# A change to a kernel

A Trainium2 kernel in raw Bass. Each change is traced through the code before it is run; then its result is given, and at the end why.

## The inputs

From the reference program:

~~~python
D_MODEL = 1024
BATCH = 1
SEQ = 1024
DEPTH = 1
ATT_HEADS = 8
HEAD_DIM = 64
D_ATT = ATT_HEADS * HEAD_DIM
Q_BLOCK = 128
ATT_SCALE = HEAD_DIM ** -0.5
FORGET_BIAS_MEAN = 2.0
D_CONV = 256
CONV_WIDTH = 31
POOL_WINDOWS = (2, 4, 8, 16)
N_POOL = len(POOL_WINDOWS)
POOL_GROUP = 64
D_POOL = N_POOL * POOL_GROUP
D_MIX = D_ATT + D_CONV + D_POOL
D_IN = 3 * D_ATT + ATT_HEADS + 2 * D_CONV + D_POOL
D_FF = 2816
FFN_CONV_WIDTH = 3
EPS = 1e-6
NEG = -1e30
DA_HEADS = 4
DA_QK = DA_HEADS * 2 * HEAD_DIM
DA_V = DA_HEADS * 2 * HEAD_DIM
NA_HEADS = 8
NA_W = NA_HEADS * HEAD_DIM
GRID_W = 64
NA_ROWS = 8
NA_COLS = 16
D_FF_2 = int(math.ceil(8 * D_MODEL / 3 / 256) * 256)
IN_COLS = 2 * DA_QK + DA_V + 3 * NA_W + 2 * D_MODEL
NEG_2 = -1e30
_drawn_inputs = setup_inputs
def setup_inputs(seed=0):
    out = dict(first_inputs(seed))
    for name, value in second_inputs(seed + 1).items():
        if name != "x":
            out[name + "_2"] = value
    return out
def setup_inputs(seed=0):
    import zlib
    import numpy as np
    out = dict(_drawn_inputs(seed))
    spreads = {}
    factors = {'norm1_g': 2.802,
     'q_norm_g': 8.0,
     'k_norm_g': 8.0,
     'conv_ln_g': 12.213,
     'conv_ln_b': 11.513,
     'norm2_g': 3.092,
     'lambda_q1_2': 8.0,
     'subln_w_2': 23.155,
     'rpb_2': 25.915,
     'post_mix_w_2': 19.899,
     'pre_ffn_w_2': 13.922,
     'post_ffn_w_2': 27.422,
     'conv_dw_b': 4.28}
    for name, (base, spread) in spreads.items():
        noise = np.random.default_rng([zlib.crc32(name.encode()), seed]).standard_normal(out[name].shape)
        drawn = base * np.exp(spread * noise) if base else spread * noise
        out[name] = __import__('jax').numpy.asarray(drawn.astype(out[name].dtype))
    for name, factor in factors.items():
        out[name] = (out[name] * factor).astype(out[name].dtype)
    return out
~~~

## The kernel

This version passes the check below. Parts that the changes do not touch are left out, as marked.

~~~python
from collections import namedtuple
from contextlib import ExitStack
import numpy as np
import concourse.bass as bass
from concourse import mybir
F32 = mybir.dt.float32
F32R = mybir.dt.float32r
ALU = mybir.AluOpType
ACT = mybir.ActivationFunctionType
P = 128
NTOK = 1024
NT = 8
# ... lines 13 to 18 left out
TOP = 229344
# ... lines 20 to 31 left out
def f32(ap):
    return ap.bitcast(F32)
# ... lines 34 to 44 left out
def weight_tiles():
# ... lines 46 to 61 left out
    t += [("wb", n, 512) for n in range(NT)]
# ... lines 63 to 72 left out
TILE = {(name, key): s for s, (name, key, _) in enumerate(TILES)}
# ... lines 74 to 90 left out
def low_engines():
    count = {"d": 0, "p": 0}
    g0, wb0 = TILE["w2in", ("g", 0)], TILE["wb", 0]
    for s in range(len(TILES)):
        on = "p" if 1 <= s <= TILE["wout", 0] or g0 < s <= wb0 else "d"
# ... lines 96 to 98 left out
SEMAPHORES = """
    aev apo bev bh bl bqs brc brn brv brw bsph bspl bsq bst bvt cc cuc cum dcst dcum dev dg0 dg1 dinv dld0 dld1
    dld2 dld3 dnck0 dnck1 dpl0 dpl1 dqs0 dqs1 dsp0 dsp1 dsp2 dsp3 dstk0 dstk1 dstk2 dsum dtab0 dtab1 dum dx2
    dya0 dya1 dyw0 dyw1 ex fad fga fgz fmu foD foP fsc fy g2a g2s gem gh gl gtc gtm gts hlh hll hp idr kone lae
    lam lnc2 lnm lnq lnrc lnrow lnsq lnst lnt lny mhl mtr mx mxh mxl nm nrb nrc nrow nsq nst pa ph pl po ps pt
    pta ptd pv pwh pwl pwo qmr qn qrc qrow qsq qsqrt qst raw0 raw1 sc sig step tad tap tex tpv tr tsc tyc ucn
    ucv uev uh ul umul usl vone vt wba wbe wbh wbl wev wh wlD wlP wsm wya x3a x3h x3l x3m xacc xh xl xs ya yn
# ... lines 106 to 111 left out
    def then_inc(self, sem, n=1):
        self.ins.then_inc(sem, n)
        self.queue.counted(sem, n)
class Queue:
    def __init__(self, e):
        self.e, self.met, self.count, self.own = e, {}, {}, None
    def wait_ge(self, sem, n):
        if n > 0 and self.met.get(id(sem), 0) < n:
            self.met[id(sem)] = n
            self.e.wait_ge(sem, n)
# ... lines 122 to 127 left out
    def act(self, out, in_, func, **kw):
        return Issued(self, self.e.activation(out, in_, func, **kw))
    def tt(self, out, a, b, op):
        return Issued(self, self.e.tensor_tensor(out, a, b, op))
# ... lines 132 to 169 left out
class Program:
    def __init__(self, nc, io, ctx):
        self.nc, self.io, self.S = nc, io, Sems(*[ctx.enter_context(nc.semaphore("s_" + n)) for n in SEMAPHORES])
# ... lines 173 to 185 left out
        self.Ah = [self.AH[:, k, :] for k in range(NT)]
        self.Al = [self.AL[:, k, :] for k in range(NT)]
# ... lines 188 to 254 left out
        self.GH = [self.UH1[:, k, :] for k in range(NU)] + self.Ah[6:8]
        self.GL = [self.UL1[:, k, :] for k in range(NU)] + self.Al[6:8]
# ... lines 257 to 277 left out
        last = Area(nc, tab_lo, TOP)
        mid = Area(nc, va_lo, pt_hi)
        self.tabS = [last.get("tabS", [P, 1664]), mid.get("tabS", [P, 1664])]
        self.mcN = last.get("mc", [P, 128], F32R)
# ... lines 282 to 295 left out
        self.MH = w.get("MH", [P, NT, NTOK], F32R)
        self.ML = w.get("ML", [P, NT, NTOK], F32R)
        mark = w.at
        w.at = lo + 76 * 1024
        self.ga = [w.get("ga", [P, NTOK]) for _ in range(8)]
# ... lines 301 to 332 left out
    def w_low(self, q, s):
        w = TILES[s][2]
        q.wait_ge(self.S.wh, s + 1)
        q.tt(self.wl[:, s % 2, 0:w], self.raw[:, s % 2, 0:w], f32(self.wh[:, s % 2, 0:w]), ALU.subtract).then_inc(
# ... lines 337 to 340 left out
    def half_product(self, q, s, hi, lo, nk, half, b, m=P, ready=None, ks=None, first=True, last=True):
        h, l = self.w_ready(q, s)
        out, c = self.bank(b)[0:m, :], HALF[half]
        ks = list(range(nk)) if ks is None else ks
        for k in ks:
            if ready:
                ready(k)
            ws = slice(k * m, k * m + m)
            q.mm(out, h[:, ws], hi[k][:, c], first and k == ks[0], False)
            q.mm(out, h[:, ws], lo[k][:, c], False, False)
            t = q.mm(out, l[:, ws], hi[k][:, c], False, last and k == ks[-1])
        if last:
            t.then_inc(self.S.gem)
            assert q.count[id(self.S.gem)] == GEM[s, half if (s, half) in GEM else 0]
    def product(self, q, s, hi, lo, nk, pr, m=P, ready=None, ks=None):
        for half in range(2):
            self.half_product(q, s, hi, lo, nk, half, 2 * pr + half, m, ready, ks)
# ... lines 358 to 452 left out
    def pe_a(self, q):
        S = self.S
        q.wait_ge(S.dcst, 32)
        def win(name, m=P):
            self.a_free(q, name)
            self.product(q, self.a_tile(name), self.Ah, self.Al, 8, self.a_pair(name), m, lambda k: q.wait_ge(S.xl, k + 1))
# ... lines 459 to 512 left out
        for kc in range(4):
            self.value_part(q, 0, kc, (self.Ah, self.Al), 0, free0, TILE["wv", (0, kc)])
        for kc in range(4):
# ... lines 516 to 540 left out
            self.value_part(q, 1, kc, (self.Ah, self.Al), 4, free1, TILE["wv", (1, kc)],
# ... lines 542 to 544 left out
        for n in range(2):
# ... lines 546 to 550 left out
            self.product(q, TILE["pw", n], [x[0][:, :] for x in self.HL1], [x[1][:, :] for x in self.HL1], 2, n)
    def act_a(self, q):
        S = self.S
# ... lines 554 to 556 left out
        for k in range(NT):
            x = self.xin[k % 3][:, :]
            q.wait_ge(self.dld(k % 3), 16 * (k // 3 + 1))
            q.act(self.Ah[k], x, ACT.Copy, scale=self.V("g1", k)).then_inc(S.xh)
# ... lines 561 to 670 left out
        for n in range(2):
            q.wait_ge(S.gem, GEM_END[wv + 7])
            q.act(self.Ah[6 + n], self.pout[n][:, :], ACT.Copy).then_inc(S.mxh)
        for n in range(2):
# ... lines 675 to 679 left out
            q.act(self.Ah[4 + n], self.cacc[n][:, :], ACT.Copy).then_inc(S.mxh)
    def dve_a(self, q):
        S = self.S
        q.wait_ge(S.dcst, 32)
        for k in range(NT):
            x = self.xin[k % 3][:, :]
            q.wait_ge(S.xh, k + 1)
            q.stt(self.Al[k], x, self.V("g1", k), f32(self.Ah[k]), ALU.mult, ALU.subtract).then_inc(S.xl)
# ... lines 688 to 694 left out
        q.tt(self.pwl[:, :], self.pwr[:, :], f32(self.pwh[:, :]), ALU.subtract).then_inc(S.pwl)
# ... lines 696 to 731 left out
        def pool_tile(i):
# ... lines 733 to 744 left out
            for b, p0, p1 in ((v, 0, 64), (u, 64, 128)):
# ... lines 746 to 749 left out
                q.stt(self.T1[i][p0:p1, :], b[p0:p1, 16:], self.cst[p0:p1, C_IW + i:C_IW + i + 1],
                      self.T1[2][p0:p1, :], ALU.mult, ALU.subtract).then_inc(S.pt)
        def low(b, n, src):
            q.wait_ge(S.hlh, n)
            q.tt(self.HL1[b][1][:, :], src, f32(self.HL1[b][0][:, :]), ALU.subtract).then_inc(S.hll)
        def first(n):
# ... lines 756 to 777 left out
        first(0)
# ... lines 779 to 789 left out
        first(1)
        second(0)
        taps(self.TAPS["k0"], 31)
        first(2)
# ... lines 794 to 797 left out
        first(3)
        taps(self.TAPS["k1"], 62)
        for n in range(4, 8):
            first(n)
# ... lines 802 to 823 left out
        for n in range(4):
# ... lines 825 to 827 left out
            q.tt(self.Al[t], src[:, :], f32(self.Ah[t]), ALU.subtract).then_inc(S.mxl)
# ... lines 829 to 831 left out
        S = self.S
# ... lines 833 to 844 left out
        after = {7: [0], 8: [1], 9: [2], 12: [3], 13: [4], 14: [5], 15: [6, 7]}
# ... lines 846 to 857 left out
        S = self.S
# ... lines 859 to 887 left out
        S = self.S
# ... lines 889 to 905 left out
        S = self.S
# ... lines 907 to 911 left out
        S = self.S
# ... lines 913 to 919 left out
    def max_halves(self, q, h):
        S = self.S
# ... lines 922 to 927 left out
        q.tt(self.mc[:, 96:104], m, f32(self.mc[:, 64:72]), ALU.subtract).then_inc(S.mhl)
    def max_rows(self, q, h):
        S = self.S
# ... lines 931 to 937 left out
    def pe_att1(self, q):
        S = self.S
        def step(n):
            h, kb = n // 8, self.KB1[n % 8]
            qt, kh, kl, qm = self.stk1[h % 3]
            ks = slice(kb * 128, kb * 128 + 128)
# ... lines 944 to 947 left out
            for c in range(kb // 4, 2):
                at = slice(max(kb * 128, c * 512), c * 512 + 512)
                out = self.pair(n % 2)[:, at]
                q.mm(out, kh[:, ks], qt[:, at], True, False)
                i = q.mm(out, kl[:, ks], qm[:, at], False, c > kb // 4)
                if c == kb // 4:
                    i = q.mm(self.pair(n % 2)[:, ks], self.maskR[:, :], self.idR[:, :], False, True)
# ... lines 955 to 977 left out
    def act_att1(self, q):
        S = self.S
# ... lines 980 to 986 left out
        def taken(h):
            q.wait_ge(S.tpv, 8 * h + 8)
            q.wait_ge(S.mxl, 2)
# ... lines 990 to 993 left out
        def high(tl):
            q.wait_ge(S.yn, 2 * tl + 2)
            q.act(self.Ah[tl], self.YT1[:, :], ACT.Copy).then_inc(S.mxh)
# ... lines 997 to 1006 left out
    def dve_att1(self, q):
        S = self.S
# ... lines 1009 to 1013 left out
        def share(h):
            a = 64 * (h % 2)
            q.wait_ge(S.dinv, 32 * h + 32)
            q.wait_ge(S.tyc, h + 1)
            q.wait_ge(S.mxl, 4 + h // 2)
            q.tt(self.YT1[a:a + 64, :], self.YS[h % 2][a:a + 64, :], self.RBc[a:a + 64, :], ALU.mult).then_inc(S.yn)
        def mixed(tl):
            q.wait_ge(S.mxh, 5 + tl)
            q.tt(self.Al[tl], self.YT1[:, :], f32(self.Ah[tl]), ALU.subtract).then_inc(S.mxl)
        for n in range(64):
            h, s = n // 8, n % 8
            for u in self.units_at(n):
                self.maxes(q, u)
            if s == 2 and h >= 2:
                share(h - 2)
            if n >= 28 and n % 16 == 12:
                mixed((n - 28) // 16)
            if s == 5:
                if h < 7:
                    self.max_halves(q, h + 1)
                if h:
                    inverse(h - 1)
            if s == 6 and h < 7:
                self.max_rows(q, h + 1)
        self.w_low(q, TILE["wout", 1])
        share(6)
        inverse(7)
        share(7)
        mixed(3)
    def pool_att1(self, q):
        S = self.S
        q.wait_ge(S.gem, GEM_END[TILE["pw", 1]])
        q.memset(f32(self.stk1[2][2][:, :]), 1.0).then_inc(S.kone)
        for h in range(8):
            a = 64 * (h % 2)
            row = 64 - h % 2
            q.wait_ge(S.tyc, h + 1)
            q.dma(self.io["s_sum"][h:h + 1, :], self.YS[h % 2][row:row + 1, :]).then_inc(S.dsum, 16)
            q.wait_ge(S.dsum, 32 * h + 16)
            q.wait_ge(S.yrc, h)
            q.wait_ge(S.mxl, 4)
            q.dma(self.scol8[:, 0:8], self.io["s_sum"][h:h + 1, :].rearrange("o (p c) -> (o p) c", c=8)).then_inc(S.dsum, 16)
            q.wait_ge(S.yrc, h + 1)
            q.wait_ge(S.dinv, 32 * h)
            q.dma(self.io["s_inv"][h:h + 1, :].rearrange("o (p c) -> (o p) c", c=8), self.scol8[:, 8:16]).then_inc(S.dinv, 16)
            q.wait_ge(S.dinv, 32 * h + 16)
            q.wait_ge(S.yn, h - 1)
            q.dma(self.RBc[a:a + 64, :], self.io["s_inv"][h:h + 1, :].to_broadcast([64, NTOK])).then_inc(S.dinv, 16)
    def att1_head(self, q, h):
        S = self.S
        q.wait_ge(S.dcum, 16)
        q.wait_ge(S.mx, 8 * (h - 1))
        q.dma(self.nck[h % 2][:, :], self.io["s_cum"][h:h + 1, :].to_broadcast([P, NTOK])).then_inc(
            (S.dnck0, S.dnck1)[h % 2], 16)
        q.wait_ge(S.dpl0, 32 * (h // 2 + 1))
        q.wait_ge(S.dpl1, 32 * (h // 2 + 1))
        q.wait_ge(S.kone, min(h, 2) + 1)
        if h == 2:
            q.wait_ge(S.mxl, 4)
        q.wait_ge(S.tsc, 8 * (h - 2))
        q.wait_ge(S.sc, 8 * (h - 2))
        qt, kh, kl, qm = self.stk1[h % 3]
        sem = (S.dstk0, S.dstk1, S.dstk2)[h % 3]
        t, r = h // 2, 64 * (h % 2)
        rr = slice(r, r + 64)
        q.dma(qt[0:64, :], self.io["s_q"][t, 0, rr, :]).then_inc(sem, 16)
        q.dma(qt[64:128, :], self.io["s_q"][t, 1, rr, :]).then_inc(sem, 16)
        q.dma(kh[0:64, :], self.io["s_k"][t, 0, rr, :]).then_inc(sem, 16)
        q.dma(kh[64:128, :], self.io["s_k"][t, 0, rr, :]).then_inc(sem, 16)
        q.dma(kl[0:64, :], self.io["s_k"][t, 1, rr, :]).then_inc(sem, 16)
        q.dma(qm[0:64, :], self.io["s_q"][t, 0, rr, :]).then_inc(sem, 16)
    def sp_att1(self, q):
        for h in range(2, 8):
            self.att1_head(q, h)
    def pe_out1(self, q):
        S = self.S
        s = TILE["wout", 0]
        order = [6, 7, 4, 5, 0, 1, 2, 3]
        def ready(k):
            q.wait_ge(S.mxl, order.index(k) + 1)
# ... lines 1094 to 1103 stand in the diff
    def act_out1(self, q):
        S = self.S
        s = TILE["wout", 0]
        def into(n):
            q.act(self.GH[n], self.XR[:, n, :], ACT.Copy, scale=self.V("g2", n)).then_inc(S.gh)
        for n in range(NT):
            if n:
                self.w_high(q, s + n + 1)
            q.wait_ge(S.wev, n + 1)
            if n < 6:
                into(n)
            if n == 0:
                q.act(self.acc2[:, :], self.XR[:, n, :], ACT.Square).then_inc(S.g2s)
            else:
                q.wait_ge(S.g2a, n - 2)
                q.act(self.sq2[n % 2][:, :], self.XR[:, n, :], ACT.Square).then_inc(S.g2s)
        q.wait_ge(S.gem, GEM_END[s + 7])
        into(6)
        into(7)
    def dve_out1(self, q):
        S = self.S
        s = TILE["wout", 0]
        def into(n):
            q.wait_ge(S.gh, n + 1)
            q.stt(self.GL[n], self.XR[:, n, :], self.V("g2", n), f32(self.GH[n]), ALU.mult, ALU.subtract).then_inc(S.gl)
        for n in range(NT):
            if n:
                self.w_low(q, s + n + 1)
            q.wait_ge(S.gem, GEM[s + n, 1])
            q.wait_ge(self.dld(n % 2), 48 + 16 * (n // 2 + 1))
            q.tt(self.XR[:, n, :], self.pair(n % 2), self.xin2[n % 2][:, :], ALU.add).then_inc(S.wev)
            if n < 6:
                into(n)
            if n == 7:
                q.wait_ge(S.g2s, 8)
                q.wait_ge(S.g2a, 6)
                q.tt(self.acc2[:, :], self.acc2[:, :], self.sq2[1][:, :], ALU.add).then_inc(S.g2a)
        into(6)
        into(7)
    def pool_out1(self, q):
        S = self.S
        for n in range(1, 7):
            q.wait_ge(S.g2s, n + 1)
            q.wait_ge(S.g2a, n - 1)
            q.tt(self.acc2[:, :], self.acc2[:, :], self.sq2[n % 2][:, :], ALU.add).then_inc(S.g2a)
    def sp_out1(self, q):
        S = self.S
        for n in range(NT):
            q.wait_ge(S.mxl, 8)
            q.wait_ge(S.wev, n - 1)
            q.dma(self.xin2[n % 2][:, :], self.io["xT"][n, :, :]).then_inc(self.dld(n % 2), 16)
            self.w_load(q, TILE["wout", 3] + n)
    STEPS1 = [(part, i) for kind, i in ffn_order() for part in
              (("g", "v") if kind == "up" else [("d", n) for n in range(NT)])]
    CHUNK = [c for c, (j0, j1) in enumerate(CH) for _ in range(j0, j1)]
    @staticmethod
    def f_tile(name, step, names):
        part, i = step
        return TILE[names[0], (part, i)] if isinstance(part, str) else TILE[names[1], (i, part[1])]
    def f1_tile(self, step):
        return self.f_tile(None, step, ("up", "down"))
    def f1_evac(self, x):
        ups = sum(isinstance(p, str) for p, _ in self.STEPS1[:x + 1])
        if isinstance(self.STEPS1[x][0], str):
            return self.S.uev, ups
        return self.S.dev, x + 1 - ups
    def u_slot_free(self, q, j, name, first):
        q.wait_ge(self.S.gem, GEM_END[TILE[name, (self.CHUNK[j - 6], 7)]] if j >= 6 else first)
    def pe_ff1(self, q):
        S = self.S
        for x, step in enumerate(self.STEPS1):
            part, i = step
            if x < 2:
                q.wait_ge(S.wev, 7 + x)
            else:
                q.wait_ge(*self.f1_evac(x - 2))
            s = self.f1_tile(step)
            if isinstance(part, str):
                self.product(q, s, self.GH, self.GL, 8, x % 2, P, lambda k: q.wait_ge(S.gl, k + 1))
            else:
                j0, j1 = CH[i]
                self.product(q, s, [self.Ah[j % NU] for j in range(j0, j1)], [self.Al[j % NU] for j in range(j0, j1)],
# ... lines 1186 to 1190 left out
    def act_ff1(self, q):
        S = self.S
        def evac(x):
# ... lines 1194 to 1204 left out
            elif part == "v":
# ... lines 1206 to 1211 left out
                q.act(self.Ah[i % NU], self.cv1[1][:, :], ACT.Copy).then_inc(S.uh)
# ... lines 1213 to 1222 left out
        def into(n):
            a = ORDER2[n]
            q.wait_ge(S.gem, GEM_END[TILE["up", ("v", 21)]] if a > 3 else GEM_END[TILE["down", (4, 7)]])
            q.act(self.Ah[a], self.XR[:, n, :], ACT.Copy, scale=self.V("pre", n)).then_inc(S.ph)
# ... lines 1227 to 1233 left out
    def dve_ff1(self, q):
        S = self.S
# ... lines 1236 to 1250 left out
        def into(n):
            a = ORDER2[n]
            q.wait_ge(S.ph, n + 1)
            q.stt(self.Al[a], self.XR[:, n, :], self.V("pre", n), f32(self.Ah[a]), ALU.mult, ALU.subtract).then_inc(S.pl)
        def evac(x):
# ... lines 1256 to 1260 left out
            elif part == "v":
# ... lines 1262 to 1267 left out
                q.tt(self.Al[i % NU], cv, f32(self.Ah[i % NU]), ALU.subtract).then_inc(S.ul)
# ... lines 1269 to 1288 left out
        S = self.S
# ... lines 1290 to 1303 left out
    def pe_proj2(self, q):
        S = self.S
        Bh, Bl = [self.Ah[a] for a in ORDER2], [self.Al[a] for a in ORDER2]
        for n, key in enumerate(self.PROJ2):
# ... lines 1308 to 1310 left out
            self.product(q, TILE["w2in", key], Bh, Bl, 8, n % 2, P, lambda k: q.wait_ge(S.pl, k + 1))
# ... lines 1312 to 1323 left out
        S = self.S
# ... lines 1325 to 1350 left out
    def dve_proj2(self, q):
        S = self.S
        for n, key in enumerate(self.PROJ2):
# ... lines 1354 to 1364 left out
            q.tt(self.HL2[b][1][:, :], self.T2[b][:, :], f32(self.HL2[b][0][:, :]), ALU.subtract).then_inc(S.bl)
# ... lines 1366 to 1377 left out
        q.tt(self.lt[:, 4:5], self.lt[:, 3:4], self.lt[:, 2:3], ALU.subtract).then_inc(S.lam)
# ... lines 1379 to 1381 left out
        S = self.S
# ... lines 1383 to 1389 left out
        S = self.S
# ... lines 1391 to 1402 left out
    def gate_steps(self, q, u, k0, k1):
        S = self.S
        n, half = u // 2, u % 2
# ... lines 1406 to 1409 left out
        for k in range(k0, k1):
            ws, a = slice(k * P, k * P + P), ORDER2[k]
            q.mm(self.bank(7), h[:, ws], self.Ah[a][:, HALF[half]], k == 0, False)
            q.mm(self.bank(7), h[:, ws], self.Al[a][:, HALF[half]], False, False)
            i = q.mm(self.bank(7), l[:, ws], self.Ah[a][:, HALF[half]], False, k == 7)
# ... lines 1415 to 1418 left out
        S = self.S
# ... lines 1420 to 1454 left out
        S = self.S
# ... lines 1456 to 1496 left out
        S = self.S
# ... lines 1498 to 1535 left out
        S = self.S
# ... lines 1537 to 1553 left out
        S = self.S
# ... lines 1555 to 1610 left out
        S = self.S
# ... lines 1612 to 1623 left out
        S = self.S
        q.wait_ge((S.dstk0, S.dstk1, S.dstk2)[h % 3], (576, 576, 384)[h % 3] + 96 * (h // 3) + (64 if part == 1 else 96))
    def na_km(self, q, h):
        S = self.S
# ... lines 1628 to 1639 left out
        S = self.S
        q.wait_ge((S.dtab0, S.dtab1)[h % 2], (64 if h % 2 == 0 else 0) + 32 * (h // 2) + 16 * part)
    def na_tab(self, q, h):
        S = self.S
# ... lines 1644 to 1649 left out
    def na_tab_keys(self, q, h):
        S = self.S
# ... lines 1652 to 1654 left out
        q.wait_ge(S.tad, 12 * (h - 1))
# ... lines 1656 to 1660 left out
    def pe_na(self, q):
        S = self.S
# ... lines 1663 to 1685 left out
        def step(n):
# ... lines 1687 to 1692 left out
            q.wait_ge(S.tad, n - 2)
            at, ks = slice(c * 512 + cols.start, c * 512 + cols.stop), slice(kb * 128, kb * 128 + 128)
            out = self.bank(n % 3)[:, cols]
            q.mm(out, kh[:, ks], qt[:, at], True, False)
            q.mm(out, kl[:, ks], qm[:, at], False, True).then_inc(S.tsc)
# ... lines 1698 to 1708 left out
        def branch(place):
            for part, a, b in places[place]:
# ... lines 1711 to 1726 left out
                if part == "wa":
# ... lines 1728 to 1732 left out
                    q.wait_ge(S.wsm, a)
                    ws = slice(k * P, k * P + P)
                    q.mm(self.bank(3), h[:, ws], self.Ah[k][:, HALF[half]], k == 0, False)
                    q.mm(self.bank(3), h[:, ws], self.Al[k][:, HALF[half]], False, False)
                    i = q.mm(self.bank(3), l[:, ws], self.Ah[k][:, HALF[half]], False, k == 3)
# ... lines 1738 to 1761 left out
    def act_na(self, q):
        S = self.S
        places = self.branch_places()
        def exps(n):
            x = self.XT[n % 4][:, self.na_step(n)[3]]
            q.wait_ge(S.tad, n + 1)
# ... lines 1768 to 1776 left out
        def high(tl):
            q.wait_ge(S.yn, 8 + 2 * tl + 2)
            q.act(self.Ah[4 + tl], self.RBN[:, :], ACT.Copy).then_inc(S.mxh)
        def branch(place):
            for part, a, b in places[place]:
# ... lines 1782 to 1791 left out
                if part == "split":
                    q.wait_ge(S.brn, 2 * a + 2)
                    q.act(self.Ah[a], yb[:, :], ACT.Copy).then_inc(S.bsph)
# ... lines 1795 to 1809 left out
    def dve_na(self, q):
        S = self.S
# ... lines 1812 to 1821 left out
        def halves(g):
# ... lines 1823 to 1829 left out
            q.tt(self.mcN[:, 96 + c:100 + c], m, f32(self.mcN[:, 64 + c:68 + c]), ALU.subtract).then_inc(S.mhl)
# ... lines 1831 to 1841 left out
        def add(n):
# ... lines 1843 to 1850 left out
            q.tt(self.XT[n % 4][:, cols], self.bank(n % 3)[:, cols], self.tabT[h % 2][:, t0:t0 + cols.stop - cols.start],
                 ALU.add).then_inc(S.tad)
# ... lines 1853 to 1862 left out
        def mixed(tl):
            q.wait_ge(S.mxh, 9 + tl)
            q.tt(self.Al[4 + tl], self.RBN[:, :], f32(self.Ah[4 + tl]), ALU.subtract).then_inc(S.mxl)
        def branch(place):
            for part, a, b in places[place]:
# ... lines 1868 to 1882 left out
                if part == "split":
                    q.wait_ge(S.bsph, a + 1)
                    q.tt(self.Al[a], yb[:, :], f32(self.Ah[a]), ALU.subtract).then_inc(S.bspl)
                if part == "wa" and b == 3:
# ... lines 1887 to 1889 left out
                    q.tt(self.gab[half], self.bank(3), self.gab[half], ALU.mult).then_inc(S.wsm)
# ... lines 1891 to 1900 left out
        for n in range(96):
# ... lines 1902 to 1914 left out
            if n >= 38 and n % 24 == 14:
                mixed((n - 38) // 24)
# ... lines 1917 to 1921 left out
        mixed(3)
    def pool_na(self, q):
        S = self.S
# ... lines 1925 to 1930 left out
            q.wait_ge(S.dsum, 32 * (8 + h) + 16)
            q.dma(self.scolN[:, 0:8], self.io["s_sum"][h:h + 1, :].rearrange("o (p c) -> (o p) c", c=8)).then_inc(S.dsum, 16)
        def inverses(h):
            a = 64 * (h % 2)
            q.wait_ge(S.yrc, 8 + h + 1)
            q.wait_ge(S.dinv, 32 * (8 + h))
            q.dma(self.io["s_inv"][h:h + 1, :].rearrange("o (p c) -> (o p) c", c=8), self.scolN[:, 8:16]).then_inc(S.dinv, 16)
            q.wait_ge(S.dinv, 32 * (8 + h) + 16)
            q.wait_ge(S.mxl, 8 + h // 2)
            q.wait_ge(S.pv, 16)
            q.dma(self.RBN[a:a + 64, :], self.io["s_inv"][h:h + 1, :].to_broadcast([64, NTOK])).then_inc(S.dinv, 16)
        def branch(place):
            for part, a, b in places[place]:
                if part == "wa":
                    n, half, k = a // 2, a % 2, b
                    if half == 0 and k == 2:
                        self.w_low(q, TILE["wa", n] + 1)
                    if k == 3:
                        q.wait_ge(S.wsm, a + 1)
                        q.dma(self.io["s_yaw"][n, :, HALF[half]], self.gab[half]).then_inc((S.dyw0, S.dyw1)[half], 16)
        for n in range(96):
            branch(2 * n)
            if n >= 15 and n % 12 == 3:
                sums((n - 15) // 12)
            if n >= 19 and n % 12 == 7:
                inverses((n - 19) // 12)
            branch(2 * n + 1)
        branch(192)
        sums(7)
        inverses(7)
    def sp_na(self, q):
        S = self.S
        places = self.branch_places()
        def y_load(h):
            q.wait_ge(S.dya0, 32 * (h + 1))
            q.wait_ge(S.dya1, 32 * (h + 1))
            q.wait_ge(S.gtm, 32)
            q.wait_ge(S.pv, 16)
            q.wait_ge(S.bspl, h - 1)
            q.dma(self.yba[h % 2][:, :], self.io["s_ya"][h, :, :]).then_inc((S.dsp0, S.dsp1)[h % 2], 16)
        def g_load(v):
            n, half = v // 2, v % 2
            q.wait_ge((S.dg0, S.dg1)[n % 2], 128)
            q.wait_ge(S.bspl, 4)
            q.wait_ge((S.dyw0, S.dyw1)[half], 16 * n)
            q.dma(self.gab[half], self.io["s_g"][n, :, HALF[half]]).then_inc((S.dsp0, S.dsp1)[half], 16)
        def branch(place):
            for part, a, b in places[place]:
                if part == "split":
                    if a < 2:
                        y_load(a + 2)
                    if a == 3:
                        g_load(0)
                        g_load(1)
                if part == "wa":
                    n, half, k = a // 2, a % 2, b
                    if half == 0 and k == 2:
                        self.w_load(q, TILE["wa", n] + 3)
                    if k == 3 and a + 2 < 16:
                        g_load(a + 2)
        self.na_tab_keys(q, 0)
        self.na_tab(q, 1)
        y_load(0)
        y_load(1)
        for n in range(96):
            h, r = n // 12, n % 12
            if r == 1 and h < 7:
                self.na_km(q, h + 1)
                if h < 6:
                    self.na_qk(q, h + 2)
            if r == 2 and h < 7:
                self.na_tab_keys(q, h + 1)
                if h < 6:
                    self.na_tab(q, h + 2)
            branch(2 * n)
            branch(2 * n + 1)
        branch(192)
    LD = [112, 112, 32, 0, 176, 176, 0, 0]
    def load8(self, i):
        S = self.S
# ... lines 2011 to 2030 stand in the diff
            self.w_low(q, TILE["wb", n] + 1)
            sem, base = self.load8(4 + i)
            q.wait_ge(S.gem, GEM[TILE["wb", n], 1])
            q.wait_ge(sem, base + 16 * (n // 4 + 1))
            q.tt(b, self.pair(n % 2), b, ALU.mult).then_inc(S.wbe)
            if n == 7:
                sem, base = self.load8(i)
                q.wait_ge(sem, base + 32)
# ... lines 2039 to 2046 stand in the diff
            i = n % 4
            sem, base = self.load8(i)
            q.wait_ge(S.wbe, n + 1)
            q.wait_ge(sem, base + 16 * (n // 4 + 1))
            q.tt(self.ga[2 * i][:, :], self.ga[2 * i][:, :], self.ga[2 * i + 1][:, :], ALU.add).then_inc(S.wba)
    def sp_wb(self, q):
        S = self.S
        def load(n):
# ... lines 2055 to 2062 stand in the diff
            q.dma(self.ga[2 * i + 1][:, :], self.io["s_g"][8 + n, :, :]).then_inc(self.load8(4 + i)[0], 16)
        for n in range(3):
            load(n)
        for n in range(NT):
            self.w_load(q, TILE["wb", n] + 3)
            if n + 3 < NT:
                load(n + 3)
    def pe_out2(self, q):
        S = self.S
        mh, ml = [self.MH[:, k, :] for k in range(NT)], [self.ML[:, k, :] for k in range(NT)]
        g0, u0 = TILE["gu", ("g", 0)], TILE["gu", ("u", 0)]
        for half in range(2):
            for n in range(NT):
                x = 8 * half + n
                q.wait_ge(S.wbe, 8)
                q.wait_ge(S.ps, 8 + x - 3)
                self.half_product(q, TILE["w2out", (half, n)], mh, ml, 8, half, (x + 1) % 4, P,
                                  lambda k: q.wait_ge(S.wbl, k + 1))
                if x == 8:
                    q.wait_ge(S.pa, 14)
                    q.wait_ge(S.mx, 192)
                    self.norm_stats(q, 4, self.acc3, 0, 4)
                    self.norm_rows(q, 4, self.rcols[:, 8:12], 0, 4)
        q.wait_ge(S.x3l, 8)
        q.wait_ge(S.ps, 24)
        self.half_product(q, g0, self.Ah, self.Al, 8, 0, 0)
        q.wait_ge(S.pa, 21)
        self.norm_stats(q, 5, self.acc3, 4, 8)
        self.norm_rows(q, 5, self.rcols[:, 12:16], 4, 8)
        self.half_product(q, u0, self.Ah, self.Al, 8, 0, 2)
        self.half_product(q, g0, self.Ah, self.Al, 8, 1, 1, P, lambda k: q.wait_ge(S.x3l, 9 + k))
        self.half_product(q, u0, self.Ah, self.Al, 8, 1, 3)
    def act_out2(self, q):
        S = self.S
        def scales(half):
            self.norm_sqrt(q, 4 + half, 4)
            q.wait_ge(S.nrow, 4 + half)
            q.act(self.RB2[:, HALF[half]], self.bank(4 + half), ACT.Copy).then_inc(S.nrb)
        def x3(n, half):
            c = HALF[half]
            q.wait_ge(S.x3a, 8 * half + n + 1)
            q.act(self.Ah[n][:, c], self.YA[:, n, c], ACT.Copy, scale=self.V("preff", n)).then_inc(S.x3h)
            if n == 0:
                q.wait_ge(S.nst, 4 + half)
                q.act(self.acc3[:, c], self.YA[:, n, c], ACT.Square).then_inc(S.xs)
            else:
                q.wait_ge(S.xacc, 7 + 7 * half + n - 2)
                q.act(self.sq3[n % 2][:, c], self.YA[:, n, c], ACT.Square).then_inc(S.xs)
        for half in range(2):
            c = HALF[half]
            for n in range(NT):
                x = 8 * half + n
                s = TILE["w2out", (half, n)]
                b = self.bank((x + 1) % 4)
                self.w_high(q, s + 1)
                q.wait_ge(S.gem, GEM[s, 0])
                q.wait_ge(S.wbl, 8)
                q.act(self.YA[:, n, c], b, ACT.Copy, scale=self.V("post", n)).then_inc(S.wya)
                if n == 0:
                    q.act(self.acc3[:, c], b, ACT.Square).then_inc(S.ps)
                else:
                    q.wait_ge(S.pa, 7 + 7 * half + n - 2)
                    q.act(self.sq3[n % 2][:, c], b, ACT.Square).then_inc(S.ps)
                if x == 8:
                    scales(0)
                elif half and n <= 4:
                    x3(2 * n - 2, 0)
                    x3(2 * n - 1, 0)
        self.w_high(q, TILE["gu", ("u", 0)])
        scales(1)
        for n in range(NT):
            x3(n, 1)
        self.w_high(q, TILE["gu", ("g", 1)])
    def dve_out2(self, q):
        S = self.S
        def mult(n, half):
            c = HALF[half]
            q.wait_ge(S.nrb, 4 + half)
            q.wait_ge(S.wya, 8 * half + n + 1)
            q.tt(self.YA[:, n, c], self.YA[:, n, c], self.RB2[:, c], ALU.mult).then_inc(S.x3m)
        def x3(n, half):
# ... lines 2144 to 2151 left out
            q.tt(y, y, f32(self.Al[n])[:, c], ALU.add).then_inc(S.x3a)
            q.wait_ge(S.x3h, 8 * half + n + 1)
            q.stt(self.Al[n][:, c], y, self.V("preff", n), f32(self.Ah[n])[:, c], ALU.mult, ALU.subtract).then_inc(S.x3l)
# ... lines 2155 to 2158 left out
        for half in range(2):
# ... lines 2160 to 2178 left out
        S = self.S
# ... lines 2180 to 2184 left out
        for half in range(2):
# ... lines 2186 to 2198 left out
        S = self.S
        return (S.dstk0, S.dstk1, S.dtab0, S.dtab1)[n % 4], (864, 864, 192, 128)[n % 4]
    def sp_out2(self, q):
        S = self.S
# ... lines 2203 to 2206 left out
        q.wait_ge(S.gem, GEM_END[TILE["wb", 7]])
        q.wait_ge(S.dx2, 128)
        for n in range(NT):
            q.dma(self.Al[n], self.io["s_x"][n, :, :]).then_inc(self.load8(n)[0], 16)
        for half in range(2):
# ... lines 2212 to 2226 left out
        S = self.S
# ... lines 2228 to 2237 left out
    def pe_ff2(self, q):
        S = self.S
# ... lines 2240 to 2242 left out
        for x, step in enumerate(self.STEPS2):
# ... lines 2244 to 2248 left out
            if isinstance(part, str):
                self.product(q, s, self.Ah, self.Al, 8, x % 2)
            else:
                j0, j1 = CH[i]
                hi, lo = self.u2(j0, j1)
                self.product(q, s, hi, lo, j1 - j0, x % 2, P, lambda k: q.wait_ge(S.ul, 22 + j0 + k + 1))
        j0, j1 = CH[4]
        hi, lo = self.u2(j0, j1)
        for x, (half, n) in enumerate(self.LAST):
            q.wait_ge(S.uev, 88)
            q.wait_ge(S.fad, x - 3)
            self.half_product(q, TILE["down2", (4, half, n)], hi, lo, j1 - j0, half, (x + 1) % 4, P,
# ... lines 2261 to 2268 left out
    def act_ff2(self, q):
        S = self.S
# ... lines 2271 to 2285 left out
        def last(x):
# ... lines 2287 to 2311 left out
        for x in range(16):
            if x < 15:
                self.w_high(q, TILE["down2", (4,) + self.LAST[x]] + 1)
            if x:
                last(x - 1)
            if x == 8:
                scales(0)
        last(15)
        scales(1)
    def dve_ff2(self, q):
        S = self.S
        def evac(x):
# ... lines 2324 to 2329 left out
            elif part == "u":
# ... lines 2331 to 2338 left out
                q.tt(self.UL2[:, i % NU, :], cv, f32(self.UH2[:, i % NU, :]), ALU.subtract).then_inc(S.ul)
# ... lines 2340 to 2345 left out
        def final(ns, half):
# ... lines 2347 to 2351 left out
            for n in ns:
                if n % 2:
# ... lines 2354 to 2356 left out
                    q.tt(self.YA[:, n, c], self.YA[:, n, c], f32(self.Al[n])[:, c], ALU.add).then_inc(S.foD)
        def last(x):
# ... lines 2359 to 2377 left out
        for x in range(16):
            if x < 15:
                self.w_low(q, TILE["down2", (4,) + self.LAST[x]] + 1)
            if x:
                last(x - 1)
            if x == 8:
                self.norm_recip(q, 7, self.rcols[:, 8:12], 4)
        last(15)
        self.norm_recip(q, 8, self.rcols[:, 12:16], 4)
        final(range(NT), 1)
    def pool_ff2(self, q):
        S = self.S
        def final(ns, half):
            c = HALF[half]
            for n in ns:
                if n % 2 == 0:
# ... lines 2394 to 2396 left out
                    q.tt(self.YA[:, n, c], self.YA[:, n, c], f32(self.Al[n])[:, c], ALU.add).then_inc(S.foP)
        for half, n in self.LAST:
# ... lines 2399 to 2406 left out
    def sp_ff2(self, q):
        S = self.S
# ... lines 2409 to 2415 left out
        for x, s in enumerate(tiles[-16:]):
# ... lines 2417 to 2419 left out
            if half == 0:
# ... lines 2421 to 2423 left out
                q.dma(self.Al[n], self.io["s_x3"][n, :, :]).then_inc(self.load8(n)[0], 16)
# ... lines 2425 to 2435 left out
    def act(self, e):
        q = Queue(e)
        for part in (self.act_a, self.act_att1, self.act_out1, self.act_ff1, self.act_proj2, self.act_att2, self.act_na,
                     self.act_wb, self.act_out2, self.act_ff2):
            part(q)
# ... lines 2441 to 2499 left out
def layout(i):
# ... lines 2501 to 2550 left out
    stages("wb", [(n, cols(i["w_branch_b_2"][0], n)) for n in range(NT)])
# ... lines 2552 to 2609 left out
    for half in range(2):
# ... lines 2611 to 2634 left out
~~~

## The check

Each version is built for the chip and then run in the instruction-level simulator with its race detector on. The run must end, and the outputs must be finite and agree with the reference within bounds. A version can fail by a data race, a semaphore race, a deadlock, NaN or inf, wrong values, a read of memory that it has not written, or a refusal by the build. The simulator fills memory that was never written with NaN and refuses most reads of bytes that still belong to an earlier tile.

## Change 1, to the kernel above

~~~diff
--- before.py
+++ after.py
@@ -1094,10 +1094,10 @@
         for n in range(2):
             q.wait_ge(S.tex, 63 + n)
             for half in range(2):
-                self.half_product(q, s + n, self.Ah, self.Al, 8, half, 2 * n + half, P, ready, order[0:7], True, False)
+                self.half_product(q, s + n, self.Ah, self.Al, 8, half, 2 * n + half, P, ready, order[:(7, 4)[n]], True, False)
         for n in range(2):
             for half in range(2):
-                self.half_product(q, s + n, self.Ah, self.Al, 8, half, 2 * n + half, P, ready, order[7:], False, True)
+                self.half_product(q, s + n, self.Ah, self.Al, 8, half, 2 * n + half, P, ready, order[(7, 4)[n]:], False, True)
         for n in range(2, NT):
             q.wait_ge(S.wev, n - 1)
             self.product(q, s + n, self.Ah, self.Al, 8, n % 2, P, None, order)
@@ -2011,20 +2011,36 @@
         return (S.dld0, S.dld1, S.dld2, S.dld3, S.dsp0, S.dsp1, S.dsp2, S.dsp3)[i], self.LD[i]
     def pe_wb(self, q):
         S = self.S
-        for n in range(NT):
-            if n < 2:
-                q.wait_ge(S.tad, 96)
-                q.wait_ge(S.wsm, 16 * n)
+        s = TILE["wb", 0]
+        def piece(n, half, ks, first, last):
+            self.half_product(q, s + n, self.Ah[4:8], self.Al[4:8], 4, half, 2 * n + half, P,
+                              lambda k: q.wait_ge(S.mxl, 9 + k), ks, first, last)
+        q.wait_ge(S.tad, 96)
+        for n in range(2):
+            q.wait_ge(S.wsm, 16 * n)
+            for half in range(2):
+                piece(n, half, ([0, 1, 2], [0, 1])[n], True, False)
+        for n in range(2):
+            for half in range(2):
+                piece(n, half, ([3], [2, 3])[n], False, True)
+        for n in range(2, NT):
             q.wait_ge(S.wbe, n - 1)
-            self.product(q, TILE["wb", n], self.Ah[4:8], self.Al[4:8], 4, n % 2, P, lambda k: q.wait_ge(S.mxl, 9 + k))
+            self.product(q, s + n, self.Ah[4:8], self.Al[4:8], 4, n % 2)
     def act_wb(self, q):
         S = self.S
+        def mixed(n):
+            q.wait_ge(S.wba, n + 1)
+            q.act(self.MH[:, n, :], self.ga[2 * (n % 4)][:, :], ACT.Copy).then_inc(S.wbh)
         for n in range(NT):
             self.w_high(q, TILE["wb", n] + 1)
-            q.wait_ge(S.wba, n + 1)
-            q.act(self.MH[:, n, :], self.ga[2 * (n % 4)][:, :], ACT.Copy).then_inc(S.wbh)
+            if n:
+                mixed(n - 1)
+        mixed(7)
     def dve_wb(self, q):
         S = self.S
+        def mixed(n):
+            q.wait_ge(S.wbh, n + 1)
+            q.tt(self.ML[:, n, :], self.ga[2 * (n % 4)][:, :], f32(self.MH[:, n, :]), ALU.subtract).then_inc(S.wbl)
         for n in range(NT):
             i = n % 4
             a, b = self.ga[2 * i][:, :], self.ga[2 * i + 1][:, :]
@@ -2039,8 +2055,9 @@
                 q.wait_ge(S.wba, 7)
                 q.wait_own()
                 q.tt(a, a, b, ALU.add).then_inc(S.wba)
-            q.wait_ge(S.wbh, n + 1)
-            q.tt(self.ML[:, n, :], a, f32(self.MH[:, n, :]), ALU.subtract).then_inc(S.wbl)
+            if n:
+                mixed(n - 1)
+        mixed(7)
     def pool_wb(self, q):
         S = self.S
         for n in range(7):
@@ -2055,8 +2072,8 @@
             i = n % 4
             q.wait_ge(S.tpv, 160)
             q.wait_ge(S.mx, 192)
-            q.wait_ge(S.dyw0, 128)
-            q.wait_ge(S.dyw1, 128)
+            q.wait_ge(S.dyw0, 16 * (n + 1))
+            q.wait_ge(S.dyw1, 16 * (n + 1))
             q.wait_ge(S.wbl, n - 3)
             q.dma(self.ga[2 * i][:, :], self.io["s_yaw"][n, :, :]).then_inc(self.load8(i)[0], 16)
             q.wait_ge((S.dg0, S.dg1)[n % 2], 128)
~~~

### Trace

1. Hunks in order.
- `pe_out1`: the first two `wout` tiles are cut at 7 and 4 k-tiles instead of 7 and 7 (banks 0 to 3, `mxl`, `gem`).
- `pe_wb`: tiles 0 and 1 become two passes of pieces over banks 0 to 3 (`mxl`, `tad`, `wsm`, `gem`). Tiles 2 to 7 lose the `ready` lambda.
- `act_wb` and `dve_wb`: the split of the mixed tile (`MH`, `ML`, `wbh`, `wbl`) moves one trip later.
- `sp_wb`: the waits on `dyw0` and `dyw1` fall from 128 to 16*(n+1), before loads into `ga` that count on `load8` semaphores.

2. `pe_out1`. `order = [6, 7, 4, 5, 0, 1, 2, 3]`. For n=0, `order[:7]` runs 6,7,4,5,0,1,2 and `order[7:]` runs 3. For n=1, `order[:4]` runs 6,7,4,5 and `order[4:]` runs 0,1,2,3. Each k appears once per half. The start flag is `first and k == ks[0]`, so k=6 starts both tiles. The end flag falls on k=3 in both. Banks are 2n+half, four distinct banks, so no start clears another group's bits; the Trainium skill's PSUM page makes that clearing a matter of one bank and quadrant. `gem` is raised for (0,0), (0,1), (1,0), (1,1), the order the old second pass had, so the assert on `GEM` holds. The remaining k of n=1 wait through `ready(k)`, already met by n=0. Closed.

3. `pe_wb`, arithmetic. Tile 0: ks [0,1,2], then [3]. Tile 1: ks [0,1], then [2,3]. Start is k=0, stop is k=3, and `ws = slice(k * m, ...)` uses the true k. `Ah[4:8][k]` needs `mxl` 9+k: `dve_na`'s `mixed(tl)` writes `Al[4+tl]` and raises `mxl` after `mxh` 9+tl, so 9+k is the right count. The last trips wait for 12, hence the lambda is not needed for n≥2 on the same queue. `gem` order is again (0,0), (0,1), (1,0), (1,1), as `product` gave.

4. `pe_wb`, banks. Tile 0 takes banks 0 and 1, tile 1 banks 2 and 3. NA scores use `self.bank(n % 3)`, and `q.wait_ge(S.tad, 96)` means all 96 reads are done. The branch product uses `self.bank(3)`; tile 1 waits `wsm` 16, the sixteenth read of bank 3. For n=2, `wbe` 1 frees pair 0; for n=3, `wbe` 2 frees pair 1; for n=7, `wbe` 6 frees pair 1 after tile 5. No conflict.

5. Does tile 1's early piece create a cycle? It needs both parts of wb 1 before tile 0 stops. `act_wb` trip 0 begins with `self.w_high(q, TILE["wb", n] + 1)`. `dve_wb` trip 0 does `w_low` for wb 1 before its wait on `GEM[TILE["wb", 0], 1]`. The low half of wb 0 comes from Pool in `pool_na`. In `dve_na` the final `mixed(3)` comes before that `w_low`, so the tile 1 piece effectively follows `mxl` 12, and nothing there waits on wb 0. The body of `w_high` is left out, but its two-slot `wh` implies that wb 1 needs only wa 7 finished. No cycle shows.

6. The delayed split. ACT trips: 0 does high(wb1); 1 does high(wb2), mixed(0); 4 does high(wb5), mixed(3); 7 does the high of the next tile, mixed(6), then mixed(7). DVE trips match: trip n does low(n+1), product n, `wbe` n+1, then mixed(n-1). For trip n, mixed(n-1) needs `wbh` n, which needs `wba` n, which Pool raises after `wbe` n. At n=7 DVE raises `wba` itself after waiting for 7, making 8, then does mixed(6) with `wbh` 7 and mixed(7) with `wbh` 8. The slot expression `ga[2 * (n % 4)]` in the helpers uses the helper's n, so slots match.

7. Reuse of `ga` under the delay. `load(n)` waits `wbl` n-3. `load(4)` overwrites slots 0 and 1 after `wbl` 1, which follows ACT's and DVE's reads of tile 0. SP issues `load(4)` in its trip 1; DVE raises `wbl` 1 in trip 1, which needs `load(1)` and wb 2, both already issued. `load(7)` in SP trip 4 needs `wbl` 4, raised in DVE trip 4; DVE trip 7 needs `load(7)` later. `w_load(wb n+3)` needs at most the low of an earlier tile. No cycle.

8. The weakened `dyw` waits as data. `load(n)` reads `s_yaw[n]`, written in two halves by `pool_na`, 16 on each semaphore per n. `g_load` waits `dyw` 16*n before reusing `gab[half]`, and the next product needs that load, so one DMA at a time is in flight per semaphore. A count of 16*(n+1) therefore means row n landed. For n=0 it is 16, for n=3 it is 64, for n=7 it is 128. Closed for DRAM.

9. The same waits as space guards. Before `sp_wb`, SP has already issued `g_load(14)` and `g_load(15)`, which wait for `dyw0` and `dyw1` at 112. So the last pair of stores from `gab` is newly unordered with loads 0 to 6, and with `MH[0]` to `MH[5]`. Does `ga`, at `lo + 76 * 1024`, or `MH`, overlap `gab`? The line that places `gab` is left out. The gap between 64 KiB of `MH` and `ML` and the 76 KiB mark would hold such buffers, but that is not shown. Other NA buffers remain guarded by `tpv` 160 and `mx` 192.

10. Semaphore guard. `load(0)` raises `dsp0` (base 176) and `load(1)` raises `dsp1`; `g_load` raises the same two, up to 176. Can DVE's wait for the last `g_load` be met by these loads? SP needs `tpv` 160 first, which needs `exps(95)`, which needs `tad` 96 from DVE's `add(95)`. Where the last `wa` part stands before that add in DVE order, its wait on `dsp` has passed and the case is closed. For half 0, PE's `q.wait_ge(S.wsm, a)` with a=15 also orders the last `dsp0` wait before the final PV, if unit 15 is issued first. If the last part stands at place 191 or 192, `dsp1` stays open. `branch_places` is left out, so this remains a risk and not a finding.

11. Weighing. Tiling, accumulation flags, `gem` order, slots and cycles all close. The riskiest new access is `load(0)` and `load(1)` beside the last `gab` round trip; for data it is closed by `dyw` 16*(n+1), and for the `dsp` counts by `tpv` 160 behind `tad` 96, as far as the printed lines reach. A semaphore race on `dsp1` ranks first among possible failures, with a data race on `gab` next. The forecast is a narrow pass.

Verdict before the run: it passes the check (chance of passing: 56 in 100).

### Result

The version failed with a semaphore race.

~~~text
SemaphoreRace: SP (I-921) increments semaphore 134:s_dsp0 from 176 to 192 and is not ordered after DVE (I-6470)'s wait for it >= 176, which can be met by SP (I-913) (incremented it to 176) and also by this update: on hardware the wait may pass after either.
~~~

## Trying a fix

SP's I-921 lifts `dsp0` from 176 to 192: `LD` gives base 176, so it is `load(0)`'s `s_g` load. I-913, likely `g_load(14)`, made 176, for which DVE's I-6470 waits before, likely, the product of unit 14. Formerly `dyw0` at 128 meant that unit's store had landed; Pool issues it after `wsm` 15, which DVE raises after its wait. The change's `dyw0` wait of 16 reaches only row 0. Step 10 feared this on `dsp1` and left `dsp0` conditional. `load(1)` repeats the slip on `dsp1`. Both increments need an order after DVE's last two waits, or after the increments that those waits counted. `wsm` 16 would give the first; `dyw` at 128 also orders the last reads of `gab`, whose place is unprinted. Waiting just before the `dsp` load keeps the row waits.

~~~diff
--- before.py
+++ after.py
@@ -2078,4 +2078,6 @@
             q.dma(self.ga[2 * i][:, :], self.io["s_yaw"][n, :, :]).then_inc(self.load8(i)[0], 16)
             q.wait_ge((S.dg0, S.dg1)[n % 2], 128)
+            q.wait_ge(S.dyw0, 128)
+            q.wait_ge(S.dyw1, 128)
             q.dma(self.ga[2 * i + 1][:, :], self.io["s_g"][8 + n, :, :]).then_inc(self.load8(4 + i)[0], 16)
         for n in range(3):
~~~

Both `dsp` increments now follow the final `wsm` updates, so DVE's waits at 176 are behind them. No cycle arises: `g_load(14)` and `g_load(15)` are already issued, and the old loads waited for the same 128. Only the first load into `ga[0]` may still run beside the last stores; an overlap with `gab` would race there, though none was reported before I-921. A fault in the delayed splits could still be hidden, so passing is likely, not certain. Chance of passing: 88 in 100.

The patched version passed the check.

The run confirms that waiting for both last stores before the `dsp` load closes the fault on `dsp0`, and covers `dsp1`; it was not run on a chip. This adds more order than the `dsp` counts need: every load but the first into `ga[0]` waits for those stores, so nearly all of the `sp_wb` hunk is taken back, while the other hunks stay. "reaches only row 0" describes the count alone: `g_load` had already waited for 112, so SP already followed the stores of rows 0 to 6. "keeps the row waits" holds of the lines only; none now emits a wait. The place of DVE's left-out wait and the match of I-913 to `g_load(14)` were inferred.

## Why change 1 failed

For a wait for at least a count, an increment that the wait did not count is safe when it is ordered after that wait, or after the increments that the wait counted. The old `dyw` count of 128 supplied the first order, through Pool's `q.wait_ge(S.wsm, a + 1)`. For n = 0 to 6 the lowered waits emit nothing in `Queue.wait_ge`, because 112 had already been met.

The failing version could go wrong on a chip. Nothing printed there makes SP wait for `g_load(14)` to land, and the Trainium skill's DMA page says that two DMAs in flight on one semaphore can fill the count early, letting DVE read stale `gab` (not run).

The trace in hindsight. Step 9 saw that the guard of the last pair of stores was lost, and step 10 found the right semaphores, but step 10 then let `dsp0` go on a condition: "if unit 15 is issued first". That condition was never established, and only `dsp1` was ranked as a risk. Step 11 then treated `tpv` 160 behind `tad` 96 as closing the counts.

Two printed places warned against this. `pe_wb` waits for `wsm` 16 separately, after `q.wait_ge(S.tad, 96)`, and both `pool_na` and `sp_na` still call `branch(192)` after their 96 steps. So branch work may follow the last score step, and the score counts do not prove that it has ended.

Step 8 is right that the counts prove each row landed in DRAM.

To carry over. When a wait is lowered because the data it guards is ready sooner, check whether its old value also ordered later increments of a shared semaphore after another engine's wait, or after the increments which that wait counted, and find what in the code still gives one of these two orders.
